# A change to a kernel

A Trainium2 kernel in raw Bass. Each change is traced through the code before it is run; then its result is given, and at the end why.

## The inputs

From the reference program:

~~~python
D_MODEL = 1024
BATCH = 1
SEQ = 2048
DEPTH = 1
D_MIX = D_MODEL
HG_HEADS = 4
HG_DK = 64
HG_DV = 64
HG_WIDTH = HG_HEADS * HG_DV
HG_CHUNK = 64
POOL_WINDOWS = (2, 4, 8, 16)
POOL_GROUPS = len(POOL_WINDOWS)
POOL_GDIM = 64
POOL_WIDTH = POOL_GROUPS * POOL_GDIM
ATT_HEADS = 8
ATT_KV_HEADS = 2
ATT_HDIM = 64
ATT_WIDTH = ATT_HEADS * ATT_HDIM
WINDOW = 128
ATT_BLOCK = WINDOW
D_FF = 2816
CONV_WIDTH = 3
EPS = 1e-6
IN_COLS = (HG_HEADS * HG_DK, HG_HEADS * HG_DK, HG_WIDTH, HG_WIDTH, POOL_WIDTH,
           ATT_WIDTH, ATT_KV_HEADS * ATT_HDIM, ATT_KV_HEADS * ATT_HDIM)
IN_SPLITS = tuple(int(s) for s in np.cumsum(IN_COLS)[:-1])
D_IN = sum(IN_COLS)
kernel_name = 'hymba_style_hybrid_block'
_drawn_inputs = setup_inputs
def setup_inputs(seed: int = 0) -> dict:
    key = jax.random.key(seed)
    ks = jax.random.split(key, 20)
    def nrm(k, shape, scale):
        return jax.random.normal(k, shape, jnp.float32) * scale
    return {
        'x': nrm(ks[0], (BATCH, SEQ, D_MODEL), 1.0),
        'c': nrm(ks[1], (BATCH, D_MODEL), 1.0),
        'w_ada': nrm(ks[2], (DEPTH, D_MODEL, 6 * D_MODEL), D_MODEL ** -0.5),
        'b_ada': nrm(ks[3], (DEPTH, 6 * D_MODEL), 0.01),
        'g_pre_mix': 1.0 + nrm(ks[4], (DEPTH, D_MODEL), 0.1),
        'g_post_mix': 1.0 + nrm(ks[5], (DEPTH, D_MODEL), 0.1),
        'w_in': nrm(ks[6], (DEPTH, D_MODEL, D_IN), D_MODEL ** -0.5),
        'hg_lb_logits': nrm(ks[7], (DEPTH, HG_HEADS * HG_DK), 1.0),
        'hg_norm': 1.0 + nrm(ks[8], (DEPTH, HG_DV), 0.1),
        'pool_w': nrm(ks[9], (DEPTH, POOL_GROUPS, POOL_GDIM, POOL_GDIM), POOL_GDIM ** -0.5),
        'pool_scale': 1.0 + nrm(ks[10], (DEPTH, POOL_WIDTH), 0.1),
        'attn_sinks': nrm(ks[11], (DEPTH, ATT_HEADS), 1.0),
        'w_out': nrm(ks[12], (DEPTH, D_MIX, D_MODEL), D_MIX ** -0.5),
        'g_pre_ffn': 1.0 + nrm(ks[13], (DEPTH, D_MODEL), 0.1),
        'g_post_ffn': 1.0 + nrm(ks[14], (DEPTH, D_MODEL), 0.1),
        'w_up': nrm(ks[15], (DEPTH, D_MODEL, 2 * D_FF), D_MODEL ** -0.5),
        'conv_w': nrm(ks[16], (DEPTH, CONV_WIDTH, 2 * D_FF), CONV_WIDTH ** -0.5),
        'conv_b': nrm(ks[17], (DEPTH, 2 * D_FF), 0.01),
        'w_down': nrm(ks[18], (DEPTH, D_FF, D_MODEL), D_FF ** -0.5),
    }
def setup_inputs(seed=0):
    import zlib
    import numpy as np
    out = dict(_drawn_inputs(seed))
    spreads = {}
    factors = {'b_ada': 3.644, 'attn_sinks': 8.0, 'conv_b': 8.0}
    for name, (base, spread) in spreads.items():
        noise = np.random.default_rng([zlib.crc32(name.encode()), seed]).standard_normal(out[name].shape)
        drawn = base * np.exp(spread * noise) if base else spread * noise
        out[name] = jnp.asarray(drawn.astype(out[name].dtype))
    for name, factor in factors.items():
        out[name] = (out[name] * factor).astype(out[name].dtype)
    return out
~~~

## The kernel

This version passes the check below. Parts that the changes do not touch are left out, as marked.

~~~python
import concourse.bass as bass
from concourse import mybir
from contextlib import ExitStack
P = 128
D = 1024
S = 2048
BT = 512
NB = S // BT
TT = BT // P
KD = D // P
DIN = 2048
FF = 2816
# ... lines 13 to 25 left out
RING = 4
IN_PAIRS = (2, 0, 4, 14, 8, 10, 12, 6)
U_IN, U_OUT = 16, 8
U_UP = tuple(2 * n for n in FH)
OFF_OUT = U_IN
OFF_UP = tuple(U_IN + U_OUT + sum(U_UP[:f]) + KD * f for f in range(3))
OFF_DN = tuple(OFF_UP[f] + U_UP[f] for f in range(3))
UNITS = OFF_DN[2] + KD
OUT_K = ((2, 3), (0, 1), (4, 5), (6, 7))
# ... lines 35 to 40 left out
ADA_SETS = 6 * D // 512
ADA_PRE = 4
ADA_AFTER = {2 * i: 4 + i for i in range(8)}
ADA_SLOT = ((0, 1), (2, 3), (4, 5), (6, 7), (0, 1), (2, 3), (8, 0), (1, 2), (3, 8), (0, 1), (8, 0), (1, 0))
ADA_BANK = 3
# ... lines 46 to 52 stand in the diff
            ks, pair = kts[u % 4], kts[u % 4] + kts[u % 4 ^ 1]
            return False, (min(ks) - min(pair)) * 512, len(ks) * 512
    return True, (u % 2) * P, P
class Steps:
# ... lines 57 to 62 left out
def hymba_block(nc, x, c, w_ada, b_ada, g_pre_mix, g_post_mix, w_in, hg_norm, pool_w, pool_scale,
# ... lines 64 to 78 left out
    ctx = ExitStack()
    with ctx:
        def sb(name, shape, dt=fp32, at=ctx):
            return at.enter_context(nc.sbuf_tensor(name, shape, dt))
        def sem(name):
            return ctx.enter_context(nc.semaphore(name))
        hTh = sb("hTh", [P, KD, BT], f32r)
        hTl = sb("hTl", [P, KD, BT], f32r)
# ... lines 87 to 99 stand in the diff
        ones = sb("ones", [P, P])
        hgmask = sb("hgmask", [P, len(LEVELS), P // 2])
        bmask = sb("bmask", [P, 2, 2, 2 * WIN], bf16)
# ... lines 103 to 123 left out
        rs = sb("rs", [P, 4, TT])
# ... lines 125 to 132 left out
        nrm = ExitStack()
        XN = sb("XN", [P, TT, D], fp32, nrm)
        nrm.close()
        mix = ExitStack()
# ... lines 137 to 142 left out
        fst = ExitStack()
# ... lines 144 to 155 left out
        early = ExitStack()
# ... lines 157 to 160 left out
        early.close()
        late = ExitStack()
        SM = sb("SM", [P, 3, 4, 2 * WIN], fp32, late)
        PT = sb("PT", [P, 2, 2, 4, P], fp32, late)
        late.close()
        mix.close()
        ffn = ExitStack()
        def fb(name, shape, dt=fp32):
            return sb(name, shape, dt, ffn)
        XN_ = fb("XN_place", [P, TT, D])
        pTh = fb("pTh", [P, FH[0], BT], f32r)
        pTl = fb("pTl", [P, FH[0], BT], f32r)
        Y = fb("Y", [P, TT, D])
# ... lines 174 to 176 left out
        ffn.close()
        pre = ExitStack()
        XN__ = sb("XN_place2", [P, TT, D], fp32, pre)
        sb("PV_place", [P, 2, 16 + BT], fp32, pre)
        AWQK = sb("AWQK", [P, 4, 512], fp32, pre)
# ... lines 182 to 186 left out
        pre.close()
        gk = ExitStack()
        AWG = sb("AWG", [P, 4, 512], fp32, gk)
        gk.close()
        quarter = lambda y: y.rearrange("p (k n) -> p k n", n=512)
# ... lines 192 to 197 stand in the diff
        ps = ctx.enter_context(nc.psum_tensor("ps", [P, 8, 512], fp32))
        names = """ada0 ada1 ada2 ada3 ada4 ada5 ada6 ada7 ada8 ada_taken ada_col ident_ready params2 mod_read ab_ready next_loaded next_sq next_r raw0 raw1 w_hi w_lo unit_done ada_mm params const_ready stage_tr stage_taken cact_ready dg_ready
          g_mm g_taken x_loaded out_stored prep_r xn_ready prep_tr t32_ready t32_split acc_taken softplus logk k_ready qk_ready
          b_ready q_softplus q_sub q_exp q_ready bexp qe_ready kdd kdexp kd_ready lev_sub lev_exp z_ready level_mm level_taken
          tok_tr tok_taken dstate_mm state_ready pool_ready pool_mm hgo_mm hgo_taken oss_ready or_ready g_softplus g_sub g_exp o_squared o_ready hgt_tr
          k_copied att_hi att_lo p_norm s_mm row_max probs es_ready p_tr p_copied pv_mm tile_done half_ready premul fin_r fin_done conv_done gelu_done
# ... lines 204 to 206 left out
        def split_place(u):
            chan, start, n = place(u)
            q = (u // 2) % 2
            if chan:
                return raw[:, q, :, start:start + n], wh[:, u % RING, :, :], wl[:, u % RING, :, :]
            return (raw[:, q, :, :].rearrange("p k n -> p (k n)")[:, start:start + n],
                    *(w[:, u % RING, :, :].rearrange("p k n -> p (k n)")[:, 0:n] for w in (wh, wl)))
        block = ctx.enter_context(nc.Block())
        @block.sync
        def _(sp):
            def rows(dst, p0, src, n):
                sp.dma_start(stage[p0:p0 + n, dst, :], src.rearrange("l (r q) -> (l r) q", q=P)).then_inc(s["params"], 16)
# ... lines 219 to 225 left out
            for a in range(2):
                sp.dma_start(stage[90:91, 0, 64 * a:64 * a + 64], hg_norm[:]).then_inc(s["params"], 16)
            def load(slot, src, kt):
                sp.dma_start(raw[:, slot, 0:kt, :], src).then_inc(s[f"raw{slot}"], 16)
            def load_ada(e, h):
                slot, _ = ada_use(e, h)
                sp.dma_start(AW[slot], w_ada_d[:, 4 * h:4 * h + 4, e * 512:e * 512 + 512]).then_inc(s[f"ada{slot}"], 16)
# ... lines 233 to 236 left out
            sp.dma_start(XN[:], x_d[0:BT, :].rearrange("(t p) d -> p t d", p=P)).then_inc(s["next_loaded"], 16)
# ... lines 238 to 242 left out
            sp.dma_start(stage[0:88, 1, :], conv_w[0, 0:2, :].rearrange("t (r q) -> (t r) q", q=P)).then_inc(s["params2"], 16)
            sp.dma_start(stage[0:44, 2, :], conv_w[0, 2:3, :].rearrange("t (r q) -> (t r) q", q=P)).then_inc(s["params2"], 16)
            sp.dma_start(stage[44:88, 2, :], conv_b.rearrange("l (r q) -> (l r) q", q=P)).then_inc(s["params2"], 16)
            sp.dma_start(sink[:], attn_sinks.to_broadcast([P, AH])).then_inc(s["params2"], 16)
            for a in range(2):
                sp.dma_start(PW32[64 * a:64 * a + 64, :, :],
                             pool_w[0, a::2, :, :].rearrange("g c d -> c g d")).then_inc(s["params2"], 16)
            for e in (4, 5):
                sp.wait_ge(s["ada_mm"], e - 3)
                load_set(e)
            sp.sem_inc(s["out_stored"], 64)
            def width(u):
                return place(u)[2] if not place(u)[0] else UK * P
            def keep(u, row=None):
                n = 2 * UK * P if width(u) == UK * P else width(u)
                dst = split_w[u if row is None else row]
                src = wt[:, u % RING, :, :, :].rearrange("p a k n -> p a (k n)").bitcast(fp32)
                if n == 2 * UK * P:
                    sp.dma_start(dst, src).then_inc(s[f"kept{u % RING}"], 16)
                else:
                    sp.dma_start(dst[:, :, 0:n], src[:, :, 0:n]).then_inc(s[f"kept{u % RING}"], 16)
            def rows_of(u, i=None):
                src = split_w[u:u + 1] if i is None else split_w[ds(i * 4 + u, 1)]
                return src.rearrange("u p a n -> p (u a) n")
            def fetch(u, i=None, n=UK * P):
                dst = wt[:, u % RING, :, :, :].rearrange("p a k n -> p a (k n)").bitcast(fp32)
                sp.dma_start(dst[:, :, 0:n], rows_of(u, i)[:, :, 0:n]).then_inc(s[f"pair{u % RING}"], 16)
# ... lines 270 to 276 stand in the diff
                sp.wait_ge(s["prep_tr"], b * 16 + 16)
                sp.dma_start(XN[:], x_d[ds((b * BT + BT) % S, BT), :].rearrange("(t p) d -> p t d", p=P))\
                  .then_inc(s["next_loaded"], 16)
            def store_out(b):
                for t in range(TT):
                    sp.wait_ge(s["fin_done"], b * 8 + TT + t + 1)
                    sp.dma_start(out_d[ds(b * BT + t * P, P), :], XT[:, t, :]).then_inc(s["out_stored"], 16)
            def first_block():
                def free_raw(q):
                    sp.wait_ge(s["w_lo"], 2 * (q - 1))
# ... lines 287 to 291 left out
                def load_half(q, w, k0, kt, n):
                    free_raw(q)
                    sp.dma_start(raw[:, q % 2, :, :].rearrange("p k n -> p (k n)")[:, 0:kt * 512]
                                 .rearrange("p (k n) -> p k n", n=512), w[:, k0:k0 + kt, n * 512:n * 512 + 512])\
                      .then_inc(s[f"raw{q % 2}"], 16)
# ... lines 297 to 300 left out
                sp.wait_ge(s["prep_tr"], KD)
                sp.wait_ge(s["ada_mm"], 5)
                load_set(6)
                load_in(4)
                sp.wait_ge(s["ada_mm"], 6)
                load_set(7)
                load_in(5)
                sp.wait_ge(s["ada_mm"], 7)
                load_set(8)
                load_in(6)
                sp.wait_ge(s["ada_mm"], 8)
                load_set(9)
                load_in(7)
                for q in range(U_OUT // 2):
                    if q < 2:
# ... lines 316 to 322 stand in the diff
                            col = i * 256 + J0[f] * P + v * FF
                            load_pair(i * 2 + OFF_UP[f] // 2 + v, w_up_d[:, :, col:col + 256])
                    if f == 0:
# ... lines 326 to 328 left out
                sp.wait_ge(s["w_lo"], UNITS)
                for u in range(UNITS - 4, UNITS):
                    keep(u)
                for v in range(RING):
                    sp.wait_ge(s[f"kept{v}"], 16 * (UNITS // RING))
                for u in range(RING):
                    sp.wait_ge(s["unit_done"], UNITS + u - RING + 1)
                    fetch(u)
                store_out(0)
            def later_block(b, last):
                ub_ = b * UNITS
                def refill(u):
                    sp.wait_ge(s["unit_done"], ub_ + (u - RING + 1))
                    fetch(u, n=width(u))
                for u in range(RING, OFF_OUT + RING):
                    refill(u)
                load_x(b)
                for u in range(OFF_OUT + RING, OFF_UP[0]):
                    refill(u)
                for f in range(3):
                    with sp.Fori(0, FH[f] // 2) as i:
                        for u in range(4):
                            sp.wait_ge(s["unit_done"], ub_ + i * 4 + (OFF_UP[f] + u - RING + 1))
# ... lines 352 to 356 left out
                for u in range(RING):
                    sp.wait_ge(s["unit_done"], ub_ + (UNITS + u - RING + 1))
# ... lines 359 to 361 left out
            with sp.Fori(1, NB) as b:
                later_block(b, False)
            sp.wait_ge(s["out_stored"], 64 * (NB + 1))
        @block.gpsimd
        def _(pool):
# ... lines 367 to 376 left out
            for l, w in enumerate(LEVELS):
# ... lines 378 to 399 left out
            for i, w in enumerate((2, 4, 8, 16)):
# ... lines 401 to 410 left out
            pool.memset(SS[:, 0, :, :], 0.0).then_inc(s["const_ready"], 1)
            def low(base, u):
                src, hi, lo = split_place(u)
                pool.wait_ge(s["w_hi"], base + (u + 1))
                pool.tensor_tensor(lo, src, hi.bitcast(fp32), ALU.subtract).then_inc(s["w_lo"], 1)
            n_pre = step.n
            def one_block(b, first):
                ub_, eb_ = b * UNITS, b * EVACS
                def refill(base, u):
                    if first:
                        pool.wait_ge(s["unit_done"], base + (u - RING + 1))
                        low(base, u)
                for u in range(RING, OFF_OUT + RING):
                    refill(ub_, u)
                step = Steps(pool, s["pool_steps"], b * POOL_STEPS + n_pre)
                pool.wait_ge(s["acc_taken"], eb_ + 10)
                one = ones[:, 0:32].rearrange("p (a n) -> p a n", a=2)
                step(pool.tensor_tensor(PV[:, :, 0:16], PVc[:], one, ALU.mult))
# ... lines 429 to 431 left out
                for a in range(2):
                    x_, cur, nxt = PV[:, a, :], WA, WB
                    step(pool.tensor_tensor(cur[:, 1:], x_[:, 1:], x_[:, 0:E_ - 1], ALU.add))
                    for n, w in enumerate((2, 4, 8)[:3 if a else 1]):
                        r = slice(64, 128) if n == 2 * a else slice(0, 128)
                        step(pool.tensor_tensor(nxt[r, 2 * w - 1:], cur[r, 2 * w - 1:], cur[r, w - 1:E_ - w], ALU.add))
                        cur, nxt = nxt, cur
                    for r, y in ((slice(0, 64), nxt), (slice(64, 128), cur)):
                        step(pool.tensor_tensor(y[r, 16:32], y[r, 16:32], corr[r, a, :], ALU.mult))
                        step(pool.tensor_tensor(R[r, a, :], y[r, 16:], invw[r, a:a + 1].to_broadcast([64, BT]), ALU.mult))
                step(pool.tensor_tensor(R[:], R[:], PV[:, :, 16:], ALU.subtract))
                step(pool.tensor_tensor(corr[:], one, one, ALU.mult))
                pool.tensor_tensor(PVc[:], PV[:, :, BT:BT + 16], one, ALU.mult).then_inc(s["pool_ready"], 1)
                assert step.n == POOL_STEPS, step.n
                if first:
                    for u in range(OFF_OUT + RING, OFF_UP[0]):
# ... lines 448 to 458 left out
        def _(pe):
            mm, tr = nc.tensor.matmul, nc.tensor.transpose
# ... lines 461 to 466 left out
            def ada_rows(e):
# ... lines 468 to 473 left out
                ins.then_inc(s["ada_mm"], 1)
# ... lines 475 to 508 left out
            def one_block(b, first):
                ub_, eb_, tb = b * UNITS, b * EVACS, b * 20 + 8
                def weights(u, i=0):
                    if first:
                        pe.wait_ge(s["w_hi"], i * 4 + (u + 1))
                        pe.wait_ge(s["w_lo"], i * 4 + (u + 1))
                    else:
                        pe.wait_ge(s[f"pair{u % RING}"], (b - 1) * (16 * (UNITS // RING)) + i * 16 + 16 * (u // RING + 1))
                def k_tile(slot, k, bank):
# ... lines 518 to 521 left out
                    if k == KD - 1:
                        ins.then_inc(s["unit_done"], 1)
                def product_tm(u, n, ks, ph, hi, lo, first, last, bank_free=None):
                    flat = lambda w, j: w[:, u % RING, :, :].rearrange("p k n -> p (k n)")[:, j * 512:j * 512 + 512]
                    for t in range(TT):
# ... lines 527 to 534 left out
                        if last and t < TT - 1:
                            ins.then_inc(s["tile_done"], 1)
                    ins.then_inc(s["unit_done"], 1)
                def unit(u):
# ... lines 539 to 541 left out
                    if not first and u >= RING:
                        pe.wait_ge(s["acc_taken"], eb_ + (u - RING + 1))
# ... lines 544 to 634 left out
                if first:
                    pe.wait_ge(s["mod_read"], ADA_SETS - ADA_PRE)
# ... lines 637 to 654 left out
                def recurrence():
# ... lines 656 to 663 left out
                    for t in range(TT):
                        for h in range(HH):
                            bank, cols = place(t, h)
                            r = slice(64 * (h % 2), 64 * (h % 2) + 64)
                            for par in range(2):
                                cidx = 2 * t + par
                                ins = mm(ps[64 * par:64 * par + 64, bank, cols],
# ... lines 671 to 674 left out
                for x_ in range(8):
# ... lines 676 to 700 left out
                    for g in range(2):
                        pe.wait_ge(s["p_copied"], b * 16 + (2 * x_ + g + 1))
                        for par in range(2):
                            ins = mm(ps[64 * par:64 * par + 64, 6 + x_ % 2, 0:256], VA[:, t + g, hh * 64:hh * 64 + 64],
# ... lines 705 to 707 left out
                def out_unit(u):
                    i = u % 4
                    weights(OFF_OUT + u)
                    if u < 2:
                        pe.wait_ge(s["t32_split"], tb + 2 * (i + 1))
                    elif u < 4:
# ... lines 714 to 719 stand in the diff
                    for t in range(TT):
                        ins = tr(ps[:, 4 + a, t * P:t * P + P], O[:, t, a * P:a * P + P], ident[:])
# ... lines 722 to 728 stand in the diff
                            pe.wait_ge(s["g_taken"], 4)
                    out_unit(u)
                    if first and u in (2, 3):
                        if u == 2:
                            pe.wait_ge(s["att_lo"], b * 8 + 8)
                        else:
# ... lines 735 to 740 stand in the diff
                        ins = transposed(k, k, (t,))
                        if t == TT - 1:
                            ins.then_inc(s["prep_tr"], 1)
                    if t == TT - 2:
                        pe.wait_ge(s["fin_done"], b * 8 + 4)
# ... lines 746 to 749 left out
                for f in range(3):
                    with pe.Fori(0, FH[f] // 2) as i:
                        def bank(u):
                            weights(OFF_UP[f] + u, i)
# ... lines 754 to 767 left out
                                    k_tile(1, k - 1, 1)
                        for u in range(2 if f == 0 else 0, 4):
                            bank(u)
                            for k in range(KD):
# ... lines 772 to 782 stand in the diff
                        weights(OFF_DN[f] + u)
                        free = None
                        if u < 4:
                            pe.wait_ge(s["p_ready"], b * NFF + (J0[f] + DN_K[f][i][-1] + 1))
                            if u == 0:
                                free = ("acc_taken", eb_ + (E_UP[f] + U_UP[f] - 3))
                        elif f == 1 and u == 4:
                            free = ("acc_taken", eb_ + (E_DN0 + 5))
                        elif f == 2 and u == 4:
# ... lines 792 to 797 left out
        def _(act):
            act.preload_act_table_set("natural_log_exp_and_others")
            def high(u):
                src, hi, _ = split_place(u)
                act.activation(hi, src, ACT.Copy).then_inc(s["w_hi"], 1)
            act.wait_ge(s["stage_taken"], 1)
            act.activation(cact[:], VT[:, 82:90], ACT.Exp, scale=-1.0).then_inc(s["act_ada"], 1)
            def next_square(t):
                act.activation(T32[:].rearrange("p a n -> p (a n)"), XN[:, t, :], ACT.Square,
                               accum_out=ss[:, 0, t:t + 1]).then_inc(s["next_sq"], 1)
            def next_inv_rms(count):
                act.wait_ge(s["next_sq"], count)
                act.activation(ss[:, 0, :], ss[:, 0, :], ACT.Ln, scale=1.0 / D, bias=eps[:]).then_inc(s["next_sq"], 1)
                act.wait_ge(s["next_sq"], count + 1)
                act.activation(rs[:, 0, :], ss[:, 0, :], ACT.Exp, scale=-0.5).then_inc(s["next_r"], 1)
            def ada_take(e):
                act.wait_ge(s["ada_mm"], e + 1)
# ... lines 815 to 817 left out
            act.wait_ge(s["next_loaded"], 16)
            for t in range(TT):
                if t:
                    act.wait_ge(s["next_sq"], t)
# ... lines 822 to 830 stand in the diff
            act.wait_ge(s["ab_ready"], 1)
            for k in range(KD):
                act.wait_ge(s["prep_tr"], k + 1)
                if k >= 2:
# ... lines 835 to 840 stand in the diff
                def refill(base, u, n=None):
                    if not first or (isinstance(u, int) and u >= UNITS):
                        return
                    act.wait_ge(s["unit_done"], base + (u - RING + 1))
                    act.wait_ge(s[f"kept{u % RING}"], base * 4 + 16 * (u // RING))
                    act.wait_ge(s[f"raw{(u // 2) % 2}"], base * 4 + 16 * (1 + u // 4))
                    high(u if n is None else n)
                def refill_in(u):
                    refill(ub_, u + 4)
                    if first and u in ADA_AFTER:
                        ada_take(ADA_AFTER[u])
                    if first and u - 1 in ADA_AFTER:
# ... lines 853 to 855 left out
                def tile_done(ph, n, t):
                    if t < TT - 1:
                        act.wait_ge(s["tile_done"], b * 24 + (6 * ph + 3 * n + t + 1))
                    else:
                        off = (OFF_OUT,) + OFF_DN
                        act.wait_ge(s["unit_done"], ub_ + (off[ph] + 4 * n + 4))
                def inv_rms(z, t, width, src, junk, signal):
                    step(act.activation(junk, src, ACT.Square, accum_out=ss[:, z, t:t + 1]))
                    step(act.activation(ss[:, z, t:t + 1], ss[:, z, t:t + 1], ACT.Ln, scale=1.0 / width, bias=eps[:]))
                    act.activation(rs[:, z, t:t + 1], ss[:, z, t:t + 1], ACT.Exp, scale=-0.5).then_inc(s[signal], 1)
                def to32(q, src, scale=None, bias=None):
# ... lines 867 to 869 left out
                    elif bias is None:
# ... lines 871 to 878 left out
                def take(e, dst):
                    act.activation(dst, ps[:, unit_bank(e, first), :], ACT.Copy).then_inc(s["acc_taken"], 1)
                def done(u):
                    act.wait_ge(s["unit_done"], ub_ + (u + 1))
# ... lines 883 to 887 left out
                if not first:
                    act.wait_ge(s["fin_done"], b * 8)
# ... lines 890 to 1023 left out
                if first:
                    for i in range(4):
                        act.wait_ge(s["g_mm"], i + 1)
                        act.activation(G[:, i // 2, (i % 2) * 512:(i % 2) * 512 + 512], ps[:, G_BANKS[i], :], ACT.Copy)\
                           .then_inc(s["g_taken"], 1)
                def half_squares(t, n):
                    tile_done(0, n, t)
                    act.activation(T32[:, n, :], ps[:, 4 * n + t, :], ACT.Square, accum_out=(
                        ss[:, 1, t:t + 1] if n else oh[:, 0, t:t + 1])).then_inc(s["half_ready"], 1)
                act.wait_ge(s["t32_split"], tb + 4)
                for t in range(TT):
                    if t:
                        act.wait_ge(s["half_ready"], b * (2 * TT + 1) + t)
                    half_squares(t, 0)
                act.wait_ge(s["half_ready"], b * (2 * TT + 1) + TT)
                act.activation(oh[:, 1, :], oh[:, 0, :], ACT.Identity, scale=1.0 / D, bias=eps[:])\
                   .then_inc(s["half_ready"], 1)
                for u in range(3, U_OUT - 1):
                    refill(ub_, OFF_OUT + u + 4)
                def post_mix(t):
                    act.wait_ge(s["half_ready"], b * (2 * TT + 1) + TT + t + 1)
                    half_squares(t, 1)
                    act.wait_ge(s["half_ready"], b * (2 * TT + 1) + TT + t + 2)
                    step(act.activation(ss[:, 1, t:t + 1], ss[:, 1, t:t + 1], ACT.Ln, scale=1.0 / D,
                                        bias=oh[:, 1, t:t + 1]))
                    act.activation(rs[:, 1, t:t + 1], ss[:, 1, t:t + 1], ACT.Exp, scale=-0.5).then_inc(s["fin_r"], 1)
                def norm2(t):
                    act.wait_ge(s["fin_done"], b * 8 + t + 1)
# ... lines 1052 to 1061 left out
                def up_step(f, i, last=False):
                    base, m = ub_ + i * 4, b * (2 * NFF) + i * 4 + 2 * J0[f]
                    jb = b * NFF + i * 2 + J0[f]
                    def take_up(u):
                        act.wait_ge(s["unit_done"], base + (OFF_UP[f] + u + 1))
# ... lines 1067 to 1086 left out
                for f in range(3):
# ... lines 1088 to 1092 left out
                    for u in range(KD):
                        refill(ub_, OFF_DN[f] + u + 4)
                        if f == 0 and u in (3, 7):
                            for t in range(TT):
                                tile_done(1, u // 4, t)
# ... lines 1098 to 1112 left out
                for t in range(TT):
                    act.wait_ge(s["y_added"], b * 16 + (8 + 12 + t + 1))
                    inv_rms(3, t, D, Y[:, t, :], XN[:, t, :], "fin_r")
                assert step.n == ACT_STEPS, step.n
# ... lines 1117 to 1120 left out
        def _(dve):
            V = nc.vector
            tt, ts, stt = V.tensor_tensor, V.tensor_scalar, V.scalar_tensor_tensor
# ... lines 1124 to 1133 left out
            pre_(ts(cact[:], cact[:], 1.0, None, ALU.add))
            pre_(V.reciprocal(cact[:], cact[:]))
            tt(CA[:], cact[:].unsqueeze(2).to_broadcast([P, KD, 32]), VT[:, 82:90].unsqueeze(2).to_broadcast([P, KD, 32]),
               ALU.mult).then_inc(s["cact_ready"], 1)
# ... lines 1138 to 1147 stand in the diff
                return pre_(V.tensor_copy(AB[:, z, 1, :], sh)) if z else V.tensor_copy(AB[:, z, 1, :], sh)
            def diagonals(z):
                pre_(tt(GC[:, z, :], MOD[:, 24 * z + 16:24 * z + 24], VT[:, 56 + 16 * z:64 + 16 * z], ALU.mult))
                for n in range(8):
                    ins = ts(DG[:, 8 * z + n, :], ident[:], GC[:, z, n:n + 1], None, ALU.mult)
# ... lines 1153 to 1157 left out
            pre_(tt(MOD[:, 0:16].rearrange("p (a n) -> p a n", n=4), ps[:, 0:4, 0:4],
                    VT[:, 0:16].rearrange("p (a n) -> p a n", n=4), ALU.add))
            scale_and_shift(0).then_inc(s["ab_ready"], 1)
            def split_first(k):
                dve.wait_ge(s["t32_ready"], k + 1)
                pre_(V.tensor_copy(hTh[:, k, :], T32[:, k % 2, :]))
                tt(hTl[:, k, :], T32[:, k % 2, :], hTh[:, k, :].bitcast(fp32), ALU.subtract).then_inc(s["t32_split"], 1)
            for k in range(4):
                split_first(k)
            dve.wait_ge(s["stage_tr"], 3)
            V.tensor_copy(CW[:, 0:2, :].rearrange("p a n -> p (a n)"), ps[:, 1, 256:344]).then_inc(s["stage_taken"], 1)
# ... lines 1169 to 1174 stand in the diff
                               sink[:].rearrange("p (g j par) -> p g par j", g=2, j=2)))
            pre_(ts(nsinks[:], sinks[:], -1.0, None, ALU.mult))
            for q in range(2):
# ... lines 1178 to 1180 left out
            for a in range(2):
                pre_(ts(corr[:, a, :], corr[:, a, :], wcol[:, a:a + 1], 1.0, ALU.mult, ALU.max))
            def one_block(b, first):
                eb_, tb = b * EVACS, b * 20 + 8
                step = Steps(dve, s["dve_steps"], b * DVE_STEPS)
                def normalise(t):
                    dve.wait_ge(s["prep_r"], b * TT + t + 1)
                    ts(XN[:, t, :], XT[:, t, :], rs[:, 2, t:t + 1], None, ALU.mult).then_inc(s["xn_ready"], 1)
                def split(q, k):
                    dve.wait_ge(s["t32_ready"], tb + (q + 1))
                    step(V.tensor_copy(hTh[:, k, :], T32[:, q % 2, :]))
                    tt(hTl[:, k, :], T32[:, q % 2, :], hTh[:, k, :].bitcast(fp32), ALU.subtract)\
                        .then_inc(s["t32_split"], 1)
                dve.wait_ge(s["softplus"], b + 1)
                step(stt(T2[:].rearrange("p a n -> p (a n)"), F[:].rearrange("p a n -> p (a n)"), 0.0,
                         T1[:].rearrange("p a n -> p (a n)"), ALU.min, ALU.subtract))
                tt(F[:], T2[:], F[:], ALU.subtract).then_inc(s["logk"], 1)
                flat = lambda y: y[:].rearrange("p a n -> p (a n)")
                for a in range(2):
                    V.tensor_tensor_scan(B[:, a, :], cmask[:], T2[:, a, :], 0.0, ALU.mult, ALU.add)\
                        .then_inc(s["b_ready"], 1)
                dve.wait_ge(s["q_softplus"], b + 1)
                stt(flat(QE), flat(Q), 0.0, flat(QE), ALU.min, ALU.subtract).then_inc(s["q_sub"], 1)
                dve.wait_ge(s["q_exp"], b + 1)
                stt(flat(Q), flat(Q), HD ** -0.5, flat(QE), ALU.mult, ALU.mult).then_inc(s["q_ready"], 1)
# ... lines 1206 to 1208 left out
                tt(chunks(T2), chunks(B)[:, :, CH - 1:CH].to_broadcast([P, 2 * NC, CH]), chunks(B), ALU.subtract)\
# ... lines 1210 to 1212 left out
                tt(QE[:], Q[:], T1[:], ALU.mult).then_inc(s["qe_ready"], 1)
# ... lines 1214 to 1220 left out
                def level_mul(l):
# ... lines 1222 to 1229 left out
                    tt(z[:, :, 0:w], z[:, :, 0:w], k[:, :, 0:w], ALU.mult).then_inc(s["z_ready"], 1)
                def level_take(o):
                    if o == 0:
                        dve.wait_ge(s["level_mm"], b * 7 + 1)
                        tt(A[:].rearrange("p t h n -> p (t h) n"), ident[:].unsqueeze(1).to_broadcast([P, 16, P]),
                           ps[:, 4, 0:16].unsqueeze(2).to_broadcast([P, 16, P]), ALU.mult).then_inc(s["level_taken"], 1)
# ... lines 1236 to 1244 left out
                def row_max(x_):
# ... lines 1246 to 1250 left out
                    tt(st[:, 2, v, :], sinks[:, hh, :], st[:, 1, v, :], ALU.add).then_inc(s["row_max"], 1)
                def normalised(x_):
# ... lines 1253 to 1257 left out
                    for n in range(4):
                        ts(SM[:, v, n, :], SM[:, v, n, :], st[:, 5, v, n:n + 1], None, ALU.mult).then_inc(s["p_norm"], 1)
                def att_low(x_):
# ... lines 1261 to 1263 left out
                    tt(hTl[place_], ps[:, 6 + x_ % 2, 0:256].rearrange("p (j q) -> p j q", j=2),
                       hTh[place_].bitcast(fp32), ALU.subtract).then_inc(s["att_lo"], 1)
# ... lines 1266 to 1273 left out
                tt(KG[:], K[:], T2[:], ALU.mult).then_inc(s["kd_ready"], 1)
                tt(R[:], Q[:], K[:], ALU.mult).then_inc(s["qk_ready"], 1)
# ... lines 1276 to 1298 left out
                stt(flat(T2), flatGT, 0.0, flat(T2), ALU.min, ALU.subtract).then_inc(s["g_sub"], 1)
# ... lines 1300 to 1308 left out
                for g in range(2):
                    dve.wait_ge(s["o_squared"], b * 2 + g + 1)
                    tt(pairs(O[:])[:, g], ps[:, 4 + g, :].rearrange("p (t j n) -> p t j n", t=TT, n=HD), pairs(GT[:])[:, g],
                       ALU.mult).then_inc(s["hgo_taken"], 1)
                att_low(0)
                T1o = flat(T1).rearrange("p (h n) -> p h n", n=HD)
                for x_ in range(1, 8):
# ... lines 1316 to 1320 left out
                    if x_ == 4:
                        dve.wait_ge(s["o_squared"], b * 2 + 2)
                        V.tensor_reduce(oss[:, 0, :], T1o, axis=AX, op=ALU.add).then_inc(s["oss_ready"], 1)
                    if x_ == 6:
                        dve.wait_ge(s["or_ready"], b + 1)
                        dve.wait_ge(s["hgo_taken"], b * 2 + 2)
                        tt(heads(O[:]), heads(O[:]), oss[:, 1, :].unsqueeze(2).to_broadcast([P, 16, HD]), ALU.mult)\
                            .then_inc(s["o_ready"], 1)
                if first:
                    dve.wait_ge(s["mod_read"], ADA_SETS - ADA_PRE)
                    pre_(tt(MOD[:, 16:48], MOD[:, 16:48], VT[:, 16:48], ALU.add))
# ... lines 1332 to 1341 left out
                def tile_done(ph, n, t):
                    if t < TT - 1:
                        dve.wait_ge(s["tile_done"], b * 24 + (6 * ph + 3 * n + t + 1))
                    else:
                        off = (OFF_OUT,) + OFF_DN
                        dve.wait_ge(s["unit_done"], b * UNITS + (off[ph] + 4 * n + 4))
                for t in range(TT):
                    dve.wait_ge(s["half_ready"], b * (2 * TT + 1) + t + 1)
# ... lines 1350 to 1360 stand in the diff
                    normalise(t - 1)
                normalise(TT - 1)
                for k in range(KD):
                    split(4 + k, k)
                for f in range(3):
                    with dve.Fori(0, FH[f] // 2) as i:
                        m = b * (2 * NFF) + i * 4 + 2 * J0[f]
                        jb = b * NFF + i * 2 + J0[f]
                        up = Steps(dve, s["dve_up"], (b * (NFF // 2) + i + J0[f] // 2) * UP_STEPS + n_pre)
                        def conv(u):
# ... lines 1371 to 1374 left out
                            up(ts(ub[:, u, 0:2], edge, 1.0, None, ALU.mult))
                            dve.wait_ge(s["acc_taken"], eb_ + i * 4 + (E_UP[f] + u + 1))
                            up(ts(cv[:, u, :], ub[:, u, 2:], tap(2), tap(3), ALU.mult, ALU.add))
                            up(ts(edge, ub[:, u, BT:], 1.0, None, ALU.mult))
                            up(stt(cv[:, u, :], ub[:, u, 1:BT + 1], tap(1), cv[:, u, :], ALU.mult, ALU.add))
                            stt(cv[:, u, :], ub[:, u, 0:BT], tap(0), cv[:, u, :], ALU.mult, ALU.add)\
                                .then_inc(s["conv_done"], 1)
                        def gated(u):
                            dve.wait_ge(s["gelu_done"], jb + (u + 1))
                            dve.wait_ge(s["conv_done"], m + (4 + 2 + u + 1))
                            tt(P32[:, u, :], cv[:, u, :], cv[:, 2 + u, :], ALU.mult).then_inc(s["prod_ready"], 1)
                        def hidden_low(u):
                            dve.wait_ge(s["ph_ready"], jb + (u + 1))
                            row = ds(i * 2 + u, 1)
                            tt(pTl[:, row, :].rearrange("p a n -> p (a n)"), P32[:, u, :],
# ... lines 1390 to 1399 left out
                        assert up.n == UP_STEPS, up.n
# ... lines 1401 to 1403 left out
                    for n in range(2 if f else 0):
                        for t in range(TT):
# ... lines 1406 to 1411 left out
                            tt(y, y, ps[:, 4 * n + t, :], ALU.add).then_inc(s["y_added"], 1)
                        if f == 1 and n == 0:
                            dve.wait_ge(s["next_r"], b + 2)
                            for t in range(TT):
                                ts(XN[:, t, :], XN[:, t, :], rs[:, 0, t:t + 1], None, ALU.mult).then_inc(s["xn_ready"], 1)
                for t in range(TT):
                    dve.wait_ge(s["fin_r"], b * 2 * TT + TT + t + 1)
                    step(stt(XN[:, t, :], Y[:, t, :], rs[:, 3, t:t + 1], G[:, 1, :], ALU.mult, ALU.mult))
                    tt(XT[:, t, :], XT[:, t, :], XN[:, t, :], ALU.add).then_inc(s["fin_done"], 1)
# ... lines 1421 to 1441 left out
~~~

## The check

Each version is built for the chip and then run in the instruction-level simulator with its race detector on. The run must end, and the outputs must be finite and agree with the reference within bounds. A version can fail by a data race, a semaphore race, a deadlock, NaN or inf, wrong values, a read of memory that it has not written, or a refusal by the build. The simulator fills memory that was never written with NaN and refuses most reads of bytes that still belong to an earlier tile. The race detector takes semaphore waits and drains, with what follows from them, as order. Queue order serves between TensorE's matmuls and transposes, except in the row-tile case below; on another engine it does not order a compute instruction's write after an earlier compute instruction's read, whatever the distance. It also counts as data races, when nothing orders them, two engines on one PSUM bank and 32-partition quadrant, reads included; two matmuls from different row tiles of one tiling mode into one bank and quadrant; and two Pool instructions in which different Q7 cores both read or both write the same 16 partitions, the cores being counted from each operand's start partition. A wait on an engine's compute instruction covers its earlier compute instructions. Most reads of SBUF or PSUM bytes last written under another tensor's name are refused, padding included.

## Change 1, to the kernel above

~~~diff
--- before.py
+++ after.py
@@ -46,7 +46,7 @@
 def ada_use(e, h):
     slot = ADA_SLOT[e][h]
     return slot, sum(s == slot for p in ADA_SLOT[:e] for s in p) + 1
-ACT_STEPS, DVE_STEPS, UP_STEPS, POOL_STEPS = 28, 92, 16, 17
+ACT_STEPS, DVE_STEPS, UP_STEPS, POOL_STEPS = 28, 88, 16, 17
 def place(u):
     for off, kts in ((OFF_OUT, OUT_K),) + tuple(zip(OFF_DN, DN_K)):
         if off <= u < off + 8:
@@ -87,13 +87,7 @@
         wt = sb("wt", [P, RING, 2, UK, P], f32r)
         wh, wl = wt[:, :, 0, :, :], wt[:, :, 1, :, :]
         raw = sb("raw", [P, 2, UK, 256])
-        res = ExitStack()
-        XT = sb("XT", [P, TT, D], fp32, res)
-        res.close()
-        dg = ExitStack()
-        DG = sb("DG", [P, 16, P], fp32, dg)
-        DG_rest = sb("DG_rest", [P, TT * D - 16 * P], fp32, dg)
-        ctx.enter_context(dg)
+        XT = sb("XT", [P, TT, D])
         T32 = sb("T32", [P, 2, BT])
         G = sb("G", [P, 2, D])
         ident = sb("ident", [P, P])
@@ -192,6 +186,7 @@
         AW = (quarter(XT[:, 0:2, :].rearrange("p t d -> p (t d)")), quarter(XT[:, 2:4, :].rearrange("p t d -> p (t d)")),
               quarter(A[:].rearrange("p t h n -> p (t h n)")), AQ[:], quarter(ZB[:].rearrange("p a n -> p (a n)")),
               quarter(ZR[:].rearrange("p a b n -> p (a b n)")), AWQK[:], AWT[:], AWG[:])
+        DG = AWQK[:].rearrange("p k (a n) -> p (k a) n", n=P)
         RB = lambda e: G[:, e % 4 // 2, (e % 2) * 512:(e % 2) * 512 + 512]
         ada_bank = lambda e: e if e < ADA_PRE else ADA_BANK
         unit_bank = lambda u, first: u % ADA_BANK if first else u % RING
@@ -270,7 +265,7 @@
             def load_x(b):
                 sp.wait_ge(s["out_stored"], b * 64 + 64)
                 if isinstance(b, int):
-                    sp.wait_ge(s["g_taken"], 4)
+                    sp.wait_ge(s["ada_mm"], ADA_SETS)
                 sp.dma_start(XT[:], x_d[ds(b * BT, BT), :].rearrange("(t p) d -> p t d", p=P))\
                   .then_inc(s["x_loaded"], 16)
             def load_next(b):
@@ -316,7 +311,8 @@
                         sp.wait_ge(s["ada_mm"], 10 + q)
                         load_set(10 + q)
                     load_half(OFF_OUT // 2 + q, w_out_d, 4 * (q % 2), 4, q // 2)
-                load_x(0)
+                    if q == 1:
+                        load_x(0)
                 for f in range(3):
                     for i in range(FH[f] // 2):
                         for v in range(2):
@@ -714,6 +710,21 @@
                         pe.wait_ge(s["att_lo"], b * 8 + (5 + i))
                     product_tm(OFF_OUT + u, u // 4, OUT_K[i], 0, hTh, hTl, i == 0, i == 3,
                                None)
+                def last_out_units():
+                    flat = lambda w, v, j: w[:, (OFF_OUT + v) % RING, :, :].rearrange("p k n -> p (k n)")[:, j * 512:j * 512 + 512]
+                    for t in range(TT):
+                        for v in (6, 7):
+                            if t == 0:
+                                weights(OFF_OUT + v)
+                            for j, k in enumerate(OUT_K[v % 4]):
+                                h, l = (y[:, k, t * P:t * P + P] for y in (hTh, hTl))
+                                mm(ps[:, 4 + t, :], h, flat(wh, v, j), start=False, stop=False)
+                                mm(ps[:, 4 + t, :], l, flat(wh, v, j), start=False, stop=False)
+                                ins = mm(ps[:, 4 + t, :], h, flat(wl, v, j), start=False, stop=(v == 7 and j == 1))
+                            if t == TT - 1:
+                                ins.then_inc(s["unit_done"], 1)
+                            elif v == 7:
+                                ins.then_inc(s["tile_done"], 1)
                 pe.wait_ge(s["p_copied"], b * 16 + 16)
                 pe.wait_ge(s["o_ready"], b + 1)
                 for a in range(2):
@@ -722,7 +733,7 @@
                     ins.then_inc(s["hgt_tr"], 1)
                 pe.wait_ge(s["es_ready"], b * 8 + 8)
                 out_unit(0)
-                for u in range(1, U_OUT):
+                for u in range(1, U_OUT - 2):
                     if u == 4:
                         pe.wait_ge(s["t32_ready"], tb + 4)
                         if first:
@@ -735,6 +746,7 @@
                             pe.wait_ge(s["g_taken"], 2)
                         for i in (2 * u - 4, 2 * u - 3):
                             gate_rows(i)
+                last_out_units()
                 for t in range(TT):
                     pe.wait_ge(s["xn_ready"], b * 8 + 4 + t + 1)
                     for k in range(4):
@@ -772,11 +784,12 @@
                                 k_tile(u, k, u)
                     for u in range(KD):
                         i = u % 4
-                        if f == 2 and u < 3:
+                        late = 1 if first else 0
+                        if f == 2 and u in (0, 1 + late, 2 + late):
                             if u == 0:
                                 pe.wait_ge(s["xn_ready"], b * 8 + 12)
                                 pe.wait_ge(s["y_added"], b * 16 + 16)
-                            for k in range(4) if u == 0 else (2 * u + 2, 2 * u + 3):
+                            for k in range(4) if u == 0 else (2 * (u - late) + 2, 2 * (u - late) + 3):
                                 if k >= 4:
                                     pe.wait_ge(s["t32_ready"], tb + (12 + k - 3))
                                 transposed(k, 4 + k % 4, range(TT)).then_inc(s["prep_tr"], 1)
@@ -822,9 +835,9 @@
                 next_square(t)
             next_inv_rms(TT)
             ada_take(1)
-            for u in range(RING):
-                act.wait_ge(s[f"raw{u // 2}"], 16)
-                high(u)
+            act.wait_ge(s["raw0"], 16)
+            high(0)
+            high(1)
             ada_take(2)
             ada_take(3)
             act.wait_ge(s["const_ready"], 1)
@@ -835,6 +848,9 @@
                     act.wait_ge(s["t32_split"], k - 1)
                 act.activation(T32[:, k % 2, :], ps[:, 4 + k % 4, :], ACT.Identity, scale=AB[:, 0, 0, k:k + 1],
                                bias=AB[:, 0, 1, k:k + 1]).then_inc(s["t32_ready"], 1)
+                if k in (3, 5):
+                    act.wait_ge(s["raw1"], 16)
+                    high(2 if k == 3 else 3)
             def one_block(b, first):
                 ub_, eb_, tb = b * UNITS, b * EVACS, b * 20 + 8
                 step = Steps(act, s["act_steps"], b * ACT_STEPS)
@@ -1138,10 +1154,12 @@
             dve.wait_ge(s["next_r"], 1)
             for t in range(TT):
                 ts(XN[:, t, :], XN[:, t, :], rs[:, 0, t:t + 1], None, ALU.mult).then_inc(s["xn_ready"], 1)
-            for u in range(RING):
+            def low_first(u):
                 src, hi, lo = split_place(u)
                 dve.wait_ge(s["w_hi"], u + 1)
                 tt(lo, src, hi.bitcast(fp32), ALU.subtract).then_inc(s["w_lo"], 1)
+            low_first(0)
+            low_first(1)
             def scale_and_shift(z):
                 sh, sc = (MOD[:, 24 * z + 8 * i:24 * z + 8 * i + 8] for i in range(2))
                 pre_(stt(AB[:, z, 0, :], sc, 1.0, VT[:, 48 + 16 * z:56 + 16 * z], ALU.add, ALU.mult))
@@ -1169,6 +1187,8 @@
             V.tensor_copy(CW[:, 2:4, :].rearrange("p a n -> p (a n)"), ps[:, 2, 256:344]).then_inc(s["stage_taken"], 1)
             for k in range(4, KD):
                 split_first(k)
+            low_first(2)
+            low_first(3)
             dve.wait_ge(s["const_ready"], 1)
             dve.wait_ge(s["params2"], 16 * 6)
             pre_(V.tensor_copy(sinks[:].rearrange("p g (par j) -> p g par j", par=2),
@@ -1350,11 +1370,11 @@
                     tt(XN[:, t, 0:512], ps[:, t, :], G[:, 0, 0:512], ALU.mult).then_inc(s["premul"], 1)
                 dve.wait_ge(s["x_loaded"], b * 16 + 16)
                 def post_mix(t):
+                    dve.wait_ge(s["half_ready"], b * (2 * TT + 1) + TT + t + 2)
+                    step(tt(XN[:, t, 512:], ps[:, 4 + t, :], G[:, 0, 512:], ALU.mult))
+                    dve.wait_ge(s["premul"], b * TT + t + 1)
                     dve.wait_ge(s["fin_r"], b * 2 * TT + t + 1)
-                    dve.wait_ge(s["premul"], b * TT + t + 1)
-                    step(stt(XN[:, t, 512:], ps[:, 4 + t, :], rs[:, 1, t:t + 1], G[:, 0, 512:], ALU.mult, ALU.mult))
-                    step(stt(XT[:, t, 0:512], XN[:, t, 0:512], rs[:, 1, t:t + 1], XT[:, t, 0:512], ALU.mult, ALU.add))
-                    tt(XT[:, t, 512:], XT[:, t, 512:], XN[:, t, 512:], ALU.add).then_inc(s["fin_done"], 1)
+                    stt(XT[:, t, :], XN[:, t, :], rs[:, 1, t:t + 1], XT[:, t, :], ALU.mult, ALU.add).then_inc(s["fin_done"], 1)
                 post_mix(0)
                 for t in range(1, TT):
                     post_mix(t)
~~~

### Trace

1. Hunks in order.
   - `DVE_STEPS` goes from 92 to 88.
   - `XT` becomes a plain tensor; the overlaid `DG`/`DG_rest` go.
   - `DG` becomes a view of `AWQK`.
   - `load_x` for block 0 waits `ada_mm` 12 instead of `g_taken` 4, and moves to q == 1 of the output-weight loads.
   - `last_out_units` replaces `out_unit(6)` and `out_unit(7)`, with tiles outermost (banks 4 to 7, `unit_done`, `tile_done`).
   - The f == 2 transposes move one unit later in the first block.
   - ACT splits `high(0..3)` into 0,1 early and 2,3 inside the prep loop (`w_hi`).
   - DVE splits `low(0..3)` into 0,1 early and 2,3 after `split_first(7)` (`w_lo`).
   - DVE `post_mix` is reordered and fused.

2. Space and shape of `DG`. The removed pair held 16·128 + (4096 − 2048) = 4096 fp32, the size of `XT`, so the footprint is unchanged. `AWQK` is [128, 4, 512]; "p k (a n) -> p (k a) n" with n = 128 gives [128, 16, 128] with dense steps. `DG[:, 8 * z + n, :]` covers 0..15.

3. Does `DG` in `AWQK` meet a live tensor? Slot 6 appears in `ADA_SLOT` only at e = 3, so no later weight load lands there. `diagonals` follows `dve.wait_ge(s["mod_read"], ADA_SETS - ADA_PRE)`, after the DVE attention loop and the `o_ready` multiply. The mix tensors under `AWQK` are in left-out lines; its name suggests Q and K, whose printed DVE readers (`tt(R[:], Q[:], K[:], ...)`) come earlier on DVE. Writer and PE reader use one name. In the FFN, the bytes under `pTh` are written only after up units, which PE issues after `gate_rows`. Nothing printed breaks it.

4. `load_x(0)`. `XT` holds slots 0 and 1, last used at e = 11 by (1, 0). `sp.wait_ge(s["ada_mm"], ADA_SETS)` covers PE's reads of all twelve sets. Is there a cycle? At q == 1 SP has already issued `load_set(11)` and pair 9. Set 11 belongs after unit 14 (`ADA_AFTER`), and PE needs only raw pairs through 8 for it (ACT's `mod_read` 7 comes behind `refill(17)`). Pair 10, issued after the wait, feeds output unit 20. SP does not block its own supplier. The old `g_taken` wait protected `DG` inside `XT`, which no longer exists there.

5. `last_out_units`. v = 6 uses slot 22 % 4 = 2 and `OUT_K[2]` = (4, 5); v = 7 uses slot 3 and (6, 7). Bank 4 + t was started by unit 4, and all these matmuls have start=False, so they accumulate. The `att_lo` waits sit with units 2 and 3, earlier on PE. `tile_done` rises at v == 7 for t = 0..2, three times as before. At t = 3 units 6 and 7 each raise `unit_done`, reaching 16 + 8 = 24, the value `off[0] + 4 + 4` asks for.

6. Can ACT starve PE here? `refill(26)` waits `unit_done` 23, now reached at the last tile. The weights that PE needs, units 22 and 23, are refilled on `unit_done` 19 and 20, before that. PE waits for nothing else in this stretch, so ACT is only later.

7. f == 2 transposes in the first block run at u = 0, 2, 3. At u = 2, 2·1 + 2 gives k = 4, 5; at u = 3, k = 6, 7. All eight remain, in order, before the n = 1 half (u = 4) takes banks 4 to 7. Units 0..3 draw weights refilled earlier, so a later transpose does not close a loop with `refill`. The ACT lines around `to32` are left out.

8. `post_mix` on DVE. ACT raises `half_ready` 4 + 1 + (t + 1) = TT + t + 2 times by the end of `half_squares(t, 1)`, so DVE reads bank 4 + t after ACT's read. The `premul` and `fin_r` waits precede the fused update, and `step` orders the upper half of `XN`. One step per tile is gone: 92 − 4 = 88.

9. Early weights. Does ACT or DVE block? ACT at k = 3 and k = 5 waits only `raw1` 16 and issues `high(2)` and `high(3)`; for k = 6, 7 it needs `t32_split` 5 and 6, which DVE's splits supply before its `low_first(2)`. No loop. `w_hi` has one producer in order.

10. `w_lo` has two producers: DVE for units 0..3, Pool for 4 onward. Before the change all four DVE increments preceded the splits, and a finished unit 0 (which needs `hTl` through k = 7) implied them. Is that still implied? Now DVE's order is low 0, low 1, `split_first(0..7)`, low 2, low 3. `t32_split` 8 fires before low 2 and low 3.

11. Pool's side: `refill` waits `unit_done` 1 for u = 4, then `low` waits `w_hi` 5. ACT's `high(4)` waits `unit_done` 1, `kept0` 16 and `raw0` 32. `free_raw(2)` waits `w_lo` 2·(2 − 1) = 2, met by DVE's first two; its remaining lines are left out. PE's `weights(0)` needs `w_hi` 1 and `w_lo` 1. So unit 0 can finish with `w_lo` at 2, and Pool's `low(4)` then adds one while DVE's low 2 or low 3 is outstanding.

12. Consequence: PE's `weights(2)` waits `w_lo` 3, which DVE's low 2 or Pool's low 4 can supply; `weights(3)` waits 4, with the same ambiguity against low 3. If left-out PE lines interleave units 0..2 and wait `w_lo` 3 first, low 3 against low 4 still remains at `weights(3)`, unless that wait too precedes unit 0's end. The Trainium skill's architecture page says that engines run in parallel and synchronize only through semaphores, so likely timing (two short DVE subtractions against the rest of PE's unit 0 and ACT's `high(4)`) is not order.

13. Weighing. The other edits close on printed lines, with `DG` in `AWQK` resting partly on a hidden layout. The split of `low_first` removes the order between two producers of `w_lo`, independent of output values; the data might still be right in a run. The forecast is a semaphore race on `w_lo` in the first block, the reservation being the left-out PE lines that start units 0 to 3.

Verdict before the run: it fails with a semaphore race (chance of passing: 30 in 100).

### Result

The version failed with a semaphore race.

~~~text
SemaphoreRace: Pool (I-847) increments semaphore 121:w_lo from 4 to 5 and is not ordered after SP (I-90)'s wait for it >= 4, which can be met by DVE (I-8201) (incremented it to 3), DVE (I-8203) (incremented it to 4) and also by DVE (I-8201) (incremented it to 3) and this update: on hardware the wait may pass after either.
~~~

## Trying a fix

Steps 11 and 12 found it: `low_first(2)` and `low_first(3)` are DVE's increments to 3 and 4, and Pool's `low(4)` makes 5. SP's wait for `w_lo` 4, likely `free_raw(3)`, counts them. Pool must be ordered after DVE's fourth increment.

~~~diff
--- before.py
+++ after.py
@@ -413,4 +413,6 @@
             def one_block(b, first):
                 ub_, eb_ = b * UNITS, b * EVACS
+                if first:
+                    pool.wait_ge(s["w_lo"], RING)
                 def refill(base, u):
                     if first:
~~~

Before Pool's first `low`, only DVE raises `w_lo`, so Pool's wait for 4 orders its increment after all four of DVE's, which covers SP's and PE's waits alike. DVE's last two need ACT's `high(2)` and `high(3)` and the eight splits, none of which needs Pool's `low(4)`, so no loop appears. No step count or space changes. The remaining risk is a second fault in the other hunks, such as `DG` over a left-out mix tensor. Chance of passing: 76 in 100.

The patched version passed the check.

The run confirms that the Pool wait closes the reported race and that no other fault shows in the check; the patched version was not run on a chip. The patch cures the fault. It gives up only the overlap of Pool's `low(4)` with DVE's last two subtractions. "Pool must be ordered after DVE's fourth increment" is too narrow: for SP's wait, an increment ordered after that wait would also be safe. `free_raw(3)` as the wait rests on left-out callers.

## Why change 1 failed

The rule is the message's: an increment that a wait did not count races when it is ordered neither after the wait nor after the increments that the wait counted, and the wait can also be met by it in place of one of them. Before the change DVE raised `w_lo` four times ahead of its splits, so a finished unit 0, which Pool's first `low` waits for, implied all four. The change puts the last two after the splits, so unit 0 can finish without them, and Pool's increment can stand in for that of `low_first(3)` at SP's wait for 4.

The Trainium skill's architecture page says that engines run in parallel and synchronize only through semaphores, so on a chip SP could reload `raw` while DVE still has `low_first(3)` to read from it: real harm if that timing occurs (not run).

The trace in hindsight. The forecast was right. Steps 10 and 11 decided it, and both hold. Step 12 followed the race to PE's `weights(2)` and `weights(3)`; the message reports SP's wait instead. Step 11 computed `free_raw(2)` at 2 but did not go on to `free_raw(3)` at 4, where the raw slot is likely reused. Step 1 says loosely that the f == 2 transposes move one unit later, where only those of k = 4 to 7 do, as step 7 has it. Steps 3, 7, 11 and 12 rested partly on left-out lines. Since the patched version adds only one Pool wait, its pass settles the doubts of steps 3 and 7 for the check, on `DG` in `AWQK` and the later transposes.

To carry over. When increments of a semaphore raised by two engines are moved later on one engine, check that something still holds the other engine's first increment behind them, or behind each wait that counts them, and test every wait on that semaphore, buffer-reuse waits on the DMA queue included.
